# A change to a kernel

A Trainium2 kernel in Tile. Each change is traced through the code before it is run; then its result is given, and at the end why.

## The inputs

From the reference program:

~~~python
D_MODEL = 1024
BATCH = 1
SEQ = 256
DEPTH = 1
HEAD_DIM = 64
ROT_DIM = HEAD_DIM // 4
ROPE_THETA = 500000.0
QBLK = 128
DA_HEADS = 4
DA_V_DIM = 2 * HEAD_DIM
DA_QK_W = DA_HEADS * 2 * HEAD_DIM
DA_V_W = DA_HEADS * DA_V_DIM
DIL_PAIRS = ((128, 1), (512, 4), (2048, 16))
DIL_GROUPS = len(DIL_PAIRS)
DIL_HEADS = 8
DIL_W = DIL_HEADS * HEAD_DIM
IN_COLS = 2 * DA_QK_W + DA_V_W + 3 * DIL_GROUPS * DIL_W + 2 * D_MODEL
N_EXPERTS = 32
TOP_K = 4
D_FF = D_MODEL
SWIGLU_ALPHA = 1.702
SWIGLU_LIMIT = 7.0
MOE_BLK = 128
DN_ALPHA = (2 * DEPTH) ** 0.25
DN_BETA = (8 * DEPTH) ** -0.25
EPS = 1e-5
kernel_name = "hybrid_diffattn_dilated_moe_deepnorm"
_drawn_inputs = setup_inputs
def setup_inputs(seed: int = 0) -> dict:
    key = jax.random.key(seed)
    ks = jax.random.split(key, 24)
    f32 = jnp.float32
    L = DEPTH
    def nrm(k, shape, scale):
        return jax.random.normal(k, shape, f32) * scale
    return {
        "x": nrm(ks[0], (BATCH, SEQ, D_MODEL), 1.0),
        "w_in": nrm(ks[1], (L, D_MODEL, IN_COLS), D_MODEL ** -0.5),
        "b_gate": nrm(ks[2], (L, 2 * D_MODEL), 0.02),
        "lam_q1": nrm(ks[3], (L, HEAD_DIM), 0.1),
        "lam_k1": nrm(ks[4], (L, HEAD_DIM), 0.1),
        "lam_q2": nrm(ks[5], (L, HEAD_DIM), 0.1),
        "lam_k2": nrm(ks[6], (L, HEAD_DIM), 0.1),
        "subln_g": 1.0 + nrm(ks[7], (L, DA_V_DIM), 0.02),
        "w_oa": nrm(ks[8], (L, DA_V_W, D_MODEL), DA_V_W ** -0.5),
        "w_ob": nrm(ks[9], (L, DIL_W, D_MODEL), DIL_W ** -0.5),
        "w_o": nrm(ks[10], (L, D_MODEL, D_MODEL), DN_BETA * D_MODEL ** -0.5),
        "ln1_g": 1.0 + nrm(ks[11], (L, D_MODEL), 0.02),
        "ln1_b": nrm(ks[12], (L, D_MODEL), 0.02),
        "w_router": nrm(ks[13], (L, D_MODEL, N_EXPERTS), D_MODEL ** -0.5),
        "b_router": nrm(ks[14], (L, N_EXPERTS), 0.01),
        "w_gu": nrm(ks[15], (L, N_EXPERTS, D_MODEL, 2 * D_FF), D_MODEL ** -0.5),
        "b_gu": nrm(ks[16], (L, N_EXPERTS, 2 * D_FF), 0.02),
        "w_down": nrm(ks[17], (L, N_EXPERTS, D_FF, D_MODEL), DN_BETA * D_FF ** -0.5),
        "b_down": nrm(ks[18], (L, N_EXPERTS, D_MODEL), 0.02),
        "ln2_g": 1.0 + nrm(ks[19], (L, D_MODEL), 0.02),
        "ln2_b": nrm(ks[20], (L, D_MODEL), 0.02),
    }
def setup_inputs(seed=0):
    import zlib
    import numpy as np
    out = dict(_drawn_inputs(seed))
    spreads = {}
    factors = {'b_gate': 7.744,
     'lam_q1': 4.492,
     'lam_k1': 3.65,
     'lam_q2': 8.0,
     'subln_g': 5.358,
     'b_router': 4.492,
     'b_gu': 8.0,
     'b_down': 6.44,
     'ln2_g': 2.835,
     'ln2_b': 2.949}
    for name, (base, spread) in spreads.items():
        noise = np.random.default_rng([zlib.crc32(name.encode()), seed]).standard_normal(out[name].shape)
        drawn = base * np.exp(spread * noise) if base else spread * noise
        out[name] = __import__('jax').numpy.asarray(drawn.astype(out[name].dtype))
    for name, factor in factors.items():
        out[name] = (out[name] * factor).astype(out[name].dtype)
    return out
~~~

## The kernel

This version passes the check below. Parts that the changes do not touch are left out, as marked.

~~~python
from contextlib import ExitStack
import concourse.bass as bass
import concourse.tile as tile
from concourse import mybir
from concourse._compat import with_exitstack
F32 = mybir.dt.float32
F32R = mybir.dt.float32r
BF = mybir.dt.bfloat16
I32 = mybir.dt.int32
U32 = mybir.dt.uint32
AF = mybir.ActivationFunctionType
OP = mybir.AluOpType
AX = mybir.AxisListType
PSUM = bass.MemoryType.PSUM
T = 256
D = 1024
NE = 32
ALPHA = 2.0 ** 0.25
EPS = 1e-5
# ... lines 20 to 23 left out
NST = 2
C_ID, C_TRI, C_IO0, C_IO1 = 0, 128, 256, 384
# ... lines 26 to 33 stand in the diff
    nc = tc.nc
    def bcast(ap):
        return bass.AP(tensor=ap.tensor, offset=ap.offset, ap=[[0, 128]] + [list(a) for a in ap.ap])
# ... lines 37 to 43 stand in the diff
        nc.sync.dma_start(xt[:, k:k + 2], x_t[:, k:k + 2])
        nc.sync.dma_start(w0[:, k * 512:k * 512 + 1024], wmix[0, :, k * 512:k * 512 + 1024])
    cst = cp.tile([128, NCONST], F32)
    nc.sync.dma_start(cst, consts)
    ident = cst[:, C_ID:C_ID + 128]
    mhalf = cst[:, C_NH:C_NH + 1]
    x1 = xp.tile([128, 2, D], F32)
    def wchunk(i):
        if i == 0:
            return w0
        w = ringa.tile([128, 4096], F32, tag="slot", name="w")
        nc.sync.dma_start(w, wmix[i])
        return w
    tri = cp.tile([128, 128], BF)
    nc.vector.tensor_copy(tri, cst[:, C_TRI:C_TRI + 128])
    ones = cp.tile([128, 128], BF)
    nc.vector.memset(ones, 1.0)
# ... lines 61 to 76 stand in the diff
        nc.scalar.copy(h, src)
        nc.vector.tensor_tensor(l, src, h.bitcast(F32), op=OP.subtract)
    for k in range(8):
        split(xh[:, k], xl[:, k], xt[:, k])
    lsum = cp.tile([128, 4], F32)
    scr = sc.tile([128, 64], F32, tag="ya", name="scr")
    pending = []
    def product(ah, al, w, kk, n, outs):
        def go(k0, first, last):
            wv = w.rearrange("p (k n) -> p k n", k=kk)
            for k in range(kk):
                if k == kk * 3 // 4:
                    while pending:
# ... lines 90 to 92 left out
                    h = ws.tile([128, 512], F32R, tag="wh", name="wh")
                    l = ws.tile([128, 512], F32R, tag="wl", name="wl")
# ... lines 95 to 103 left out
    def proj(i):
        acc = [ps1.tile([128, 512], F32, tag="acc", name="acc", bufs=4) for _ in range(2)]
# ... lines 106 to 108 left out
    def proj_qk(i):
        acc = proj(i)
# ... lines 111 to 127 left out
                p = ps1.tile([128, 4, 128], F32, tag="tp", name="tp", bufs=2)
# ... lines 129 to 133 left out
    def proj_v(i):
        acc = proj(i)
# ... lines 136 to 144 left out
    nc.sync.dma_start(lamt.rearrange("p a d -> p (a d)"), bcast(lam))
    nc.sync.dma_start(slg, bcast(subln))
    va = proj_v(2)
    for j in range(2):
        nc.vector.tensor_tensor_reduce(scr, lamt[:, 2 * j], lamt[:, 2 * j + 1], scale=1.0, scalar=0.0,
                                       op0=OP.mult, op1=OP.add, accum_out=lsum[:, j:j + 1])
    nc.scalar.activation(lsum[:, 0:2], lsum[:, 0:2], AF.Exp)
    nc.vector.tensor_scalar(lsum[:, 2:3], lsum[:, 0:1], lsum[:, 1:2], LAMBDA_INIT, op0=OP.subtract, op1=OP.add)
# ... lines 153 to 160 stand in the diff
        for c in range(2):
            s = ps1.tile([128, 2, T], F32, tag="s", name="s", bufs=2)
            rs = slice(c * 64, c * 64 + 64)
            for t in range(2):
                nc.tensor.matmul(s[:, t], qa[rs, h, t * 128:t * 128 + 128], ka[rs, h, :], start=True, stop=True)
            for t in range(2):
                i = 2 * c + t
                nc.vector.tensor_tensor_reduce(e[:, c, t], s[:, t], msk[:, t, 0:256], scale=1.0, scalar=-3e38,
                                               op0=OP.add, op1=OP.max, accum_out=st[:, i:i + 1])
        nc.vector.tensor_scalar(st[:, 4:8], st[:, 0:4], -0.125, None, op0=OP.mult)
# ... lines 171 to 178 left out
        p = ps1.tile([128, 2, 2, 128], F32, tag="tp", name="tp", bufs=2)
# ... lines 180 to 194 left out
        nc.vector.tensor_scalar(sq[:, 2:4], sq[:, 0:2], 1.0 / 128, EPS, op0=OP.mult, op1=OP.add)
        nc.gpsimd.tensor_tensor(sq[:, 4:6], sq[:, 2:4], mhalf.to_broadcast([128, 2]), op=OP.pow)
        p2 = ps1.tile([128, 2, 128], F32, tag="tp", name="tp", bufs=2)
        for t in range(2):
            nc.vector.scalar_tensor_tensor(ya[:, t], o[:, t], sq[:, 4 + t:5 + t], slg, op0=OP.mult, op1=OP.mult)
            nc.tensor.transpose(p2[:, t], ya[:, t], ident)
        split(yah[:, h], yal[:, h], p2.rearrange("p a b -> p (a b)"))
    qg, kg, vg = [], [], []
    for g in range(3):
# ... lines 204 to 211 stand in the diff
            ts = slice(t * 128, t * 128 + 128)
            ss = [ps1.tile([128, 512], F32, tag="s", name="s", bufs=2) for _ in range(2)]
            for g, cs, ks in ((0, slice(0, 256), slice(0, 256)), (1, slice(256, 384), ts), (2, slice(384, 512), ts)):
                for j in range(2):
                    rs = slice(j * 64, j * 64 + 64)
                    nc.tensor.matmul(ss[j][:, cs], qg[g][rs, c, ts], kg[g][rs, c, ks], start=True, stop=True)
            eT = []
            for j in range(2):
                e = sc.tile([128, 512], F32, tag="e", name="ed", bufs=2)
                st = sc.tile([128, 4], F32, tag="std", name="std", bufs=3)
                nc.vector.tensor_tensor_reduce(e, ss[j], msk[:, t, 256:768], scale=1.0, scalar=-3e38,
                                               op0=OP.add, op1=OP.max, accum_out=st[:, 0:1])
                nc.vector.tensor_scalar(st[:, 1:2], st[:, 0:1], -0.125, None, op0=OP.mult)
                nc.scalar.activation(e, e, AF.Exp, bias=st[:, 1:2], scale=0.125, accum_out=st[:, 2:3])
                nc.vector.reciprocal(st[:, 3:4], st[:, 2:3])
                nc.vector.tensor_scalar(e, e, st[:, 3:4], None, op0=OP.mult)
                p = ps1.tile([128, 4, 128], F32, tag="tp", name="tp", bufs=2)
                for k in range(4):
                    nc.tensor.transpose(p[:, k], e[:, k * 128:k * 128 + 128], ident)
                eT.append(sc.tile([128, 4, 128], F32, tag="pT", name="eT"))
                nc.scalar.copy(eT[j], p)
            for k in range(4):
                v = (vg[0][:, 0], vg[0][:, 1], vg[1][:, t], vg[2][:, t])[k]
                for j in range(2):
# ... lines 236 to 258 stand in the diff
        for k in ks:
            for c in cs:
                h, l = alloc(k, c)
                split(h, l, wv[:, k, c * 512:c * 512 + 512])
                out[k, c] = (h, l)
        return out
    def three(o, ah, al, hl, k, t, first, last):
        ts = slice(t * 128, t * 128 + 128)
        nc.tensor.matmul(o, ah[:, k, ts], hl[0], start=first, stop=False)
        nc.tensor.matmul(o, ah[:, k, ts], hl[1], start=False, stop=False)
        nc.tensor.matmul(o, al[:, k, ts], hl[0], start=False, stop=last)
    def fresh(k, c):
        h = ws.tile([128, 512], F32R, tag="wh", name="wh")
        l = ws.tile([128, 512], F32R, tag="wl", name="wl")
        return h, l
    def accs():
        return [[ps1.tile([128, 512], F32, tag="acc", name="acc", bufs=4) for _ in range(2)] for _ in range(2)]
# ... lines 276 to 283 stand in the diff
            for k in range(4):
                hl = pieces(w, [k], [c], fresh)[k, c]
                for t in range(2):
                    three(acc[t][c], yh, yl, hl, k, t, k == 0, k == 3)
            for t in range(2):
                g = gates[:, t, 2 * b + c]
                nc.vector.scalar_tensor_tensor(g, g, 1.0, acc[t][c], op0=OP.add, op1=OP.mult)
                if b == 1:
                    nc.vector.tensor_tensor(g, g, gates[:, t, c], op=OP.add)
                    p = ps1.tile([128, 4, 128], F32, tag="tp", name="tp", bufs=2)
                    for k in range(4):
                        nc.tensor.transpose(p[:, k], g[:, k * 128:k * 128 + 128], ident)
                    h = mh[:, 4 * c:4 * c + 4, t * 128:t * 128 + 128]
# ... lines 297 to 446 stand in the diff
        e = bass.ds(nc.sync.value_load(idx, min_val=0, max_val=NE - 1), 1)
        return [w[e].rearrange("o p f -> (o p) f") for w in EW]
    def fetch(w, s, n, parts=1):
        for i in range(parts):
            sl = slice(i * n // parts, (i + 1) * n // parts)
            nc.sync.dma_start(w[:, sl], s[:, sl])
    filled = [0]
    def fill():
        i = filled[0]
        filled[0] += 1
        if i >= len(ITEMS):
            return
        if ITEMS[i] == "norm":
            norm_table(i)
            return
        j, c = ITEMS[i]
        if c == 0:
            src[j] = sources(j, order[0:1, j:j + 1] if j >= NST else None)
        n = 4112 if c == 0 else 4096
# ... lines 466 to 490 stand in the diff
                nc.tensor.transpose(p[:, t], og[:, t], ident)
            nc.scalar.copy(ogT, p)
# ... lines 493 to 499 stand in the diff
                for t in range(2):
                    nc.tensor.matmul(p[:, i, 0:n], x1[:, t, (k + i) * 128:(k + i) * 128 + 128], oh[:, t, 0:n],
                                     start=t == 0, stop=t == 1)
# ... lines 503 to 509 stand in the diff
        return bias
    def expert_in(ws_, xg, b, n, act, done):
        g = psg.tile([128, 512], F32, tag="gu", name="gu")
# ... lines 513 to 519 stand in the diff
            if done and k % 4 == 3:
                done()
# ... lines 522 to 537 stand in the diff
            nc.vector.scalar_tensor_tensor(act[:, 4 * n:4 * n + 4], h[:, :, 1], 1.0, sg, op0=OP.add, op1=OP.mult)
        later(2, flip)
    def expert_out(ws_, act, ogT, done):
        d = psg.tile([128, 512], F32, tag="gu", name="dn")
# ... lines 542 to 545 left out
                                 start=k == 0, stop=k == 7)
        for k in range(8):
# ... lines 548 to 554 stand in the diff
                                  for n in range(2)])
    y = psy.tile([128, 2, 2, 512], F32)
    touched = set()
    def add_to_y(lhs, rhs, t, n):
        nc.tensor.matmul(y[:, t, n], lhs, rhs, start=(t, n) not in touched, stop=False, skip_group_check=True)
        touched.add((t, n))
    def cols(a, k, j):
        return [a[:, k + t, j:j + 1] for t in range(2)]
    def io(b):
        return cst[:, C_IO0 + 128 * b:C_IO0 + 128 * b + 128]
    key = cp.tile([128, NE], F32)
    col = cp.tile([NE, 4], F32)
# ... lines 567 to 592 left out
    def sort_b():
# ... lines 594 to 598 left out
    def gates_of_four():
# ... lines 600 to 603 left out
        for t in range(2):
            nc.vector.tensor_scalar(gw[:, t], gw[:, t], gs[:, 4 + t:5 + t], None, op0=OP.mult)
            nc.vector.tensor_tensor(eq[:, t], eq[:, t], gw[:, t][:, :, None].to_broadcast([128, 4, NE]), op=OP.mult)
            nc.vector.tensor_reduce(rg[:, 2 + t], eq[:, t].rearrange("p j e -> p e j"), axis=AX.X, op=OP.add)
    def sort_c():
        p = psm.tile([NE, 4, 128], F32, tag="m", name="prt")
        for j in range(4):
            nc.tensor.transpose(p[:, j], rg[:, j], ident)
        nc.vector.tensor_copy(rgT, p)
    def sort_d():
        p = psm.tile([128, 4, NE], F32, tag="m", name="prs")
        for j in range(4):
# ... lines 616 to 626 stand in the diff
        for m in range(1, 4):
            nc.gpsimd.tensor_scalar(ov[:, 2], ov[:, 0], 64.0 * m, None, op0=OP.is_gt)
            nc.gpsimd.tensor_tensor(ov[:, 1], ov[:, 1], ov[:, 2], op=OP.add)
        nc.gpsimd.memset(cums, 0.0)
        nc.gpsimd.tensor_copy(cums[:, 0, 1:], ov[:, 1])
        for m in range(5):
            s = 1 << m
            a, b = cums[:, m % 2], cums[:, (m + 1) % 2]
            nc.gpsimd.tensor_copy(b[:, 1:1 + s], a[:, 1:1 + s])
# ... lines 636 to 679 stand in the diff
                later(2, lambda t=t, n=n: (add_to_y(rgT[:, 2 + t], bdn[:, n * 512:n * 512 + 512], t, n),
# ... lines 681 to 697 stand in the diff
                residual()
            if n == 1 and j + 1 < NE:
                prepare(j + 1)
        for b in range(nb):
            w6 = [chunks.get((j, c)) for c in range(6)]
            expert_out(w6, acts[b], ogTs[b], fill if b == nb - 1 else None)
    drain()
    lnt = chunks["norm"]
# ... lines 706 to 714 stand in the diff
            nc.vector.tensor_scalar(sel[:, 1], cum[:, 0:NE], cnt, -64.0, op0=OP.subtract, op1=OP.mult)
            nc.vector.tensor_tensor(sel[:, 1], sel[:, 1], cap, op=OP.add)
            for i, row in enumerate([oc[:, 0], sel[:, 1], rgs[:, 0], rgs[:, 1], rgs[:, 2], rgs[:, 3]]):
                nc.vector.tensor_tensor_reduce(sel[:, 2], sel[:, 0], row, scale=1.0, scalar=0.0, op0=OP.mult,
                                               op1=OP.add, accum_out=val[:, i:i + 1])
            nc.vector.tensor_copy(ei, val[:, 0:1])
            for t in range(2):
                nc.vector.tensor_scalar(val[:, 2 + t:3 + t], val[:, 2 + t:3 + t], val[:, 1:2], None, op0=OP.subtract)
            sr = sources(NE, ei[0:1, 0:1])
# ... lines 724 to 739 stand in the diff
            expert_out(w6, act, ogT, None)
            drain()
            nc.vector.tensor_scalar(cnt, cnt, 1.0, None, op0=OP.add)
    for t in range(2):
        stt = cp.tile([128, 2, 6], F32, tag="bns", name="bns", bufs=2)
        mv = cp.tile([128, 4], F32, tag="mv", name="mv", bufs=2)
        for c in range(2):
            nc.vector.bn_stats(stt[:, c], y[:, t, c])
        norm_end(stt, mv)
        hs = [x1[:, t, c * 512:c * 512 + 512] for c in range(2)]
        gb = [(lnt[:, c * 512:c * 512 + 512], lnt[:, D + c * 512:D + c * 512 + 512]) for c in range(2)]
# ... lines 751 to 768 left out
def _layout(inputs):
# ... lines 770 to 789 left out
    bias = inputs["b_gu"][0].reshape(NE, 2, 8, 128).transpose(0, 3, 2, 1).reshape(NE, 128, 16)
# ... lines 791 to 793 left out
    dn = inputs["w_down"][0].reshape(NE, 2, 4, 128, D).transpose(1, 0, 3, 2, 4).reshape(2, NE, 128, 4096)
# ... lines 795 to 802 left out
    c[:, C_IOE:C_IOE + NE] = p[:NE]
# ... lines 804 to 806 left out
    for t in range(2):
        c[:, C_CC + 16 * t:C_CC + 16 * t + 16] = np.concatenate([cos[t], cos[t]], axis=1)
        c[:, C_SS + 16 * t:C_SS + 16 * t + 16] = np.concatenate([-sin[t], sin[t]], axis=1)
    e = np.arange(NE)
    key = (31 - e) + np.where(e < NST, 65536.0 * (NST - e), 0.0)
    c[:, C_KEY:C_KEY + NE] = key
    c[:NE, C_KEYC] = key
# ... lines 814 to 819 stand in the diff
    m = np.full((2, 128, 768), NEG, np.float32)
    q = order.reshape(2, 128, 1)
    k = order.reshape(1, 1, T)
    m[:, :, 0:256][k <= q] = 0.0
    m[:, :, 256:512][(k <= q) & (q - k <= 128)] = 0.0
    ks = order.reshape(2, 1, 128)
    m[:, :, 512:640][(ks <= q) & ((q - ks) % 4 == 0)] = 0.0
    m[:, :, 640:768][(ks <= q) & ((q - ks) % 16 == 0)] = 0.0
    a["masks"] = m.transpose(1, 0, 2)
    return a, order
_ARGS = ["x_tok", "x_t", "wmix", "b_gate", "lam", "subln", "ln", "lnc", "w_r", "b_r", "wg0", "wg1", "wg2", "wg3", "wd0",
         "wd1", "b_down", "consts", "masks"]
def kernel(**inputs):
# ... lines 833 to 838 left out
    for name in _ARGS:
        a = np.ascontiguousarray(laid[name])
        arrays[f"in_{name}_dram"] = a
        args.append(nc.dram_tensor(f"in_{name}_dram", a.shape, mybir.dt.from_np(a.dtype), kind="ExternalInput").ap())
    args.append(nc.dram_tensor("out_0_dram", (2, 128, D), F32, kind="ExternalOutput").ap())
# ... lines 844 to 850 left out
~~~

## The check

Each version is built for the chip and then run in the instruction-level simulator with its race detector on. The run must end, and the outputs must be finite and agree with the reference within bounds. A version can fail by a data race, a semaphore race, a deadlock, NaN or inf, wrong values, a read of memory that it has not written, or a refusal by the build. The simulator fills memory that was never written with NaN and refuses most reads of bytes that still belong to an earlier tile. Tile gives a tile its slot at its first write; tiles of one tag take their slots in the order in which the code first writes them, while other ready work may be reordered; a deadlock over slots is found when the kernel is built.

## Change 1, to the kernel above

~~~diff
--- before.py
+++ after.py
@@ -26,8 +26,8 @@
 C_CC, C_SS = 512, 544
 C_KEY, C_POS, C_CAP = 576, 608, 640
 C_KEYC, C_ECOL = 672, 673
-C_NH, C_IOE, C_FOLD = 674, 675, 707
-NCONST = 739
+C_NH, C_IOE, C_FOLD, C_ONE = 674, 675, 707, 739
+NCONST = 740
 @with_exitstack
 def layer(ctx: ExitStack, tc: tile.TileContext, x_tok, x_t, wmix, b_gate, lam, subln, ln, lnc, w_r, b_r,
           wg0, wg1, wg2, wg3, wd0, wd1, b_down, consts, masks, out):
@@ -37,7 +37,7 @@
     cp = ctx.enter_context(tc.tile_pool(name="cp", bufs=1, side="left"))
     ringa = ctx.enter_context(tc.tile_pool(name="ringa", bufs=3, side="left"))
     xp = ctx.enter_context(tc.tile_pool(name="xp", bufs=1, side="right"))
-    wk0 = ctx.enter_context(tc.tile_pool(name="wk0", bufs=1, side="right"))
+    gp = ctx.enter_context(tc.tile_pool(name="gp", bufs=1, side="right"))
     xt = ringa.tile([128, 8, T], F32, tag="slot", name="xt")
     w0 = ringa.tile([128, 4096], F32, tag="slot", name="w")
     for k in range(0, 8, 2):
@@ -61,16 +61,17 @@
     mix = ExitStack()
     att = ExitStack()
     mp = mix.enter_context(tc.tile_pool(name="mp", bufs=1, side="right"))
-    ws = mix.enter_context(tc.tile_pool(name="ws", bufs=3, side="right"))
+    ws = mix.enter_context(tc.tile_pool(name="ws", bufs=4, side="right"))
     ap = att.enter_context(tc.tile_pool(name="ap", bufs=1, side="left"))
     sc = att.enter_context(tc.tile_pool(name="sc", bufs=2, side="left"))
     ps1s = ExitStack()
     ps1 = ps1s.enter_context(tc.tile_pool(name="ps1", bufs=1, space=PSUM))
     msk = ap.tile([128, 2, 768], F32)
-    bc = mp.tile([128, 2, D], F32, tag="bc", name="bgate")
-    wr = mp.tile([128, 8, NE], F32, tag="wr", name="wr")
+    wr = mp.tile([128, 8, NE], F32, name="wr")
     brow = mp.tile([128, NE], F32, name="brow")
+    csr = mp.tile([128, NE], F32, name="csr")
     wrg = mp.tile([128, 8, NE], F32, name="wrg")
+    bc = mp.tile([128, D], F32, tag="bc", name="bgate")
     xh = mp.tile([128, 8, T], F32R, tag="ah", name="xh")
     xl = mp.tile([128, 8, T], F32R, tag="al", name="xl")
     def split(h, l, src):
@@ -153,8 +154,11 @@
     neglam = lsum[:, 3:4]
     nc.vector.tensor_scalar(neglam, lsum[:, 2:3], -1.0, None, op0=OP.mult)
     nc.vector.tensor_scalar(slg, slg, 1.0 - LAMBDA_INIT, None, op0=OP.mult)
-    yah = mp.tile([128, 4, T], F32R, tag="yah", name="yah")
-    yal = mp.tile([128, 4, T], F32R, tag="yal", name="yal")
+    g0 = gp.tile([128, 4112], F32, tag="g0", name="g0")
+    g1 = gp.tile([128, 4112], F32, tag="g1", name="g1")
+    gates = g0[:, 0:4096].rearrange("p (t g n) -> p t g n", t=2, g=4)
+    yah, yal, ybh, ybl = [g1[:, i * 1024:i * 1024 + 1024].bitcast(F32R).rearrange("p (k n) -> p k n", k=4)
+                          for i in range(4)]
     for h in range(4):
         e = sc.tile([128, 2, 2, T], F32, tag="e", name="e", bufs=2)
         st = sc.tile([128, 16], F32, tag="st", name="st")
@@ -204,8 +208,6 @@
         qg.append(proj_qk(3 + 3 * g))
         kg.append(proj_qk(4 + 3 * g))
         vg.append(proj_v(5 + 3 * g))
-    ybh = mp.tile([128, 4, T], F32R, tag="ybh", name="ybh")
-    ybl = mp.tile([128, 4, T], F32R, tag="ybl", name="ybl")
     for c in range(4):
         o = ps1.tile([128, 2, 128], F32, tag="acc", name="o", bufs=4)
         for t in range(2):
@@ -236,23 +238,23 @@
                     nc.tensor.matmul(o[j * 64:j * 64 + 64, t], v[:, c * 128 + j * 64:c * 128 + j * 64 + 64], eT[j][:, k],
                                      start=k == 0, stop=k == 3)
         split(ybh[:, c], ybl[:, c], o.rearrange("p a b -> p (a b)"))
-    gates = mp.tile([128, 2, 4, 512], F32, tag="gates", name="gates")
-    nc.sync.dma_start(bc.rearrange("p a d -> p (a d)"), bcast(b_gate))
+    nc.sync.dma_start(bc, bcast(b_gate[0:D]))
     nc.sync.dma_start(x1, x_tok)
     nc.sync.dma_start(wr, w_r)
     lncol = cp.tile([128, 2, 8], F32, name="lncol")
     nc.sync.dma_start(lncol, lnc)
     nc.sync.dma_start(brow, bcast(b_r))
     nc.gpsimd.tensor_tensor(wrg, wr, lncol[:, 0][:, :, None].to_broadcast([128, 8, NE]), op=OP.mult)
-    def proj_gate(g):
+    def proj_gate(g, bc):
         acc = proj(12 + g)
         for t in range(2):
-            nc.vector.tensor_tensor(gates[:, t, g], acc[t], bc[:, g // 2, (g % 2) * 512:(g % 2) * 512 + 512],
+            nc.vector.tensor_tensor(gates[:, t, g], acc[t], bc[:, (g % 2) * 512:(g % 2) * 512 + 512],
                                     op=OP.add)
             nc.scalar.activation(gates[:, t, g], gates[:, t, g], AF.Tanh, scale=0.5)
     att.close()
     ringb = ExitStack()
     ringbp = ringb.enter_context(tc.tile_pool(name="ringb", bufs=4, side="left", reuse_waits="tile"))
+    wk0 = ringb.enter_context(tc.tile_pool(name="wk0", bufs=1, side="left", reuse_waits="tile"))
     def pieces(w, ks, cs, alloc):
         wv = w.rearrange("p (k n) -> p k n", k=4)
         out = {}
@@ -276,8 +278,11 @@
     mh = mp.tile([128, 8, T], F32R, tag="ah", name="mh")
     ml = mp.tile([128, 8, T], F32R, tag="al", name="ml")
     for b, (yh, yl) in enumerate(((yah, yal), (ybh, ybl))):
-        proj_gate(2 * b)
-        proj_gate(2 * b + 1)
+        if b:
+            bc = mp.tile([128, D], F32, tag="bc", name="bgate")
+            nc.sync.dma_start(bc, bcast(b_gate[D:]))
+        proj_gate(2 * b, bc)
+        proj_gate(2 * b + 1, bc)
         acc = accs()
         w = wchunk(16 + b)
         for c in range(2):
@@ -297,150 +302,23 @@
                     nc.scalar.activation(h, p, AF.Copy, scale=0.5)
                     nc.vector.scalar_tensor_tensor(ml[:, 4 * c:4 * c + 4, t * 128:t * 128 + 128], p, 0.5,
                                                    h.bitcast(F32), op0=OP.mult, op1=OP.subtract)
-    lnt = mp.tile([128, 2, D], F32, tag="bc", name="ln1t")
-    nc.sync.dma_start(lnt.rearrange("p a d -> p (a d)"), bcast(ln[0].rearrange("a d -> (a d)")))
-    p = ps1.tile([128, NE], F32, tag="s", name="bw", bufs=2)
+    p = ps1.tile([128, 2, NE], F32, tag="s", name="bw", bufs=2)
     for k in range(8):
-        nc.tensor.matmul(p, lncol[:, 1, k:k + 1].to_broadcast([128, 128]), wr[:, k], start=k == 0, stop=k == 7)
-    nc.vector.tensor_tensor(brow, brow, p, op=OP.add)
-    acc = accs()
-    w = wchunk(18)
-    for k in range(4):
-        for c in range(2):
-            hl = pieces(w, [k], [c], fresh)[k, c]
-            for t in range(2):
-                three(acc[t][c], mh, ml, hl, k, t, k == 0, False)
-    w = wchunk(19)
-    w3h = mp.tile([128, 4, 2, 512], F32R, tag="gates", name="w3h")
-    w3l = [mp.tile([128, 2, 512], F32R, tag=n, name="w3l") for n in ("yah", "yal", "ybh", "ybl")]
-    hls = pieces(w, range(4), range(2), lambda k, c: (w3h[:, k, c], w3l[k][:, c]))
-    for t in range(2):
-        for c in range(2):
-            for k in range(4):
-                three(acc[t][c], mh, ml, hls[k, c], 4 + k, t, False, k == 3)
-    lg = cp.tile([128, 2, NE], F32)
-    top = cp.tile([128, 2, 8], F32)
-    tix = cp.tile([128, 2, 8], U32)
-    tixf = cp.tile([128, 2, 4], F32)
-    eq = mp.tile([128, 2, 4, NE], F32, tag="wr", name="eq")
-    mkb = cp.tile([128, 2, NE], BF)
-    io32 = cst[:, C_IOE:C_IOE + NE]
-    pr = ps1.tile([128, 2, NE], F32, tag="s", name="pr", bufs=2)
-    rg = cp.tile([128, 4, NE], F32)
-    oh0 = wk0.tile([128, 2, 64 * NST], F32, name="oh0")
-    xg0 = wk0.tile([128, 8, 64 * NST], F32, name="xg0")
-    def normed(t, c):
-        if c == 0:
-            mvs[t] = (cp.tile([128, 2, 6], F32, tag="bns", name="bns", bufs=2),
-                      cp.tile([128, 4], F32, tag="mv", name="mv", bufs=2))
-        zs = x1[:, t, c * 512:c * 512 + 512]
-        nc.vector.scalar_tensor_tensor(zs, zs, ALPHA, acc[t][c], op0=OP.mult, op1=OP.add)
-        nc.vector.bn_stats(mvs[t][0][:, c], zs)
-    def norm_end(stt, mv):
-        nc.vector.bn_aggr(mv[:, 0:2], stt)
-        nc.vector.tensor_scalar(mv[:, 2:3], mv[:, 1:2], EPS, None, op0=OP.add)
-        nc.gpsimd.tensor_tensor(mv[:, 3:4], mv[:, 2:3], mhalf, op=OP.pow)
-    def norm_rows(t):
-        norm_end(*mvs[t])
-        for c in range(2):
-            z = x1[:, t, c * 512:c * 512 + 512]
-            nc.vector.tensor_scalar(z, z, mvs[t][1][:, 0:1], mvs[t][1][:, 3:4], op0=OP.subtract, op1=OP.mult)
-    def flip_rows(t):
-        out = []
-        for c in range(2):
-            p = ps1.tile([128, 4, 128], F32, tag="tp", name="tp", bufs=2)
-            for k in range(4):
-                nc.tensor.transpose(p[:, k], x1[:, t, (4 * c + k) * 128:(4 * c + k) * 128 + 128], ident)
-            zT = ws.tile([128, 4, 128], F32, tag="wl" if t else "wh", name="zT")
-            nc.scalar.copy(zT, p)
-            out.append(zT)
-        return out
-    def logits(t, zT):
-        lt = ps1.tile([128, 128], F32, tag="s", name="lt", bufs=2)
-        for c in range(2):
-            for k in range(4):
-                nc.tensor.matmul(lt[32 * k:32 * k + 32, :], wrg[:, 4 * c + k], zT[c][:, k], start=c == 0, stop=c == 1)
-        lts = ws.tile([128, 128], F32, tag="lts", name="lts", bufs=1)
-        nc.scalar.copy(lts, lt)
-        lp = ps1.tile([128, NE], F32, tag="tp", name="lp", bufs=2)
-        nc.tensor.matmul(lp, lts, cst[:, C_FOLD:C_FOLD + NE], start=True, stop=True)
-        return lp
-    def top4(t, lp):
-        nc.vector.tensor_tensor(lg[:, t], lp, brow, op=OP.add)
-        nc.vector.max(top[:, t], lg[:, t])
-        nc.vector.max_index(tix[:, t], top[:, t], lg[:, t])
-        nc.vector.tensor_copy(tixf[:, t], tix[:, t, 0:4])
-        nc.vector.tensor_tensor(eq[:, t], io32[:, None, :].to_broadcast([128, 4, NE]),
-                                tixf[:, t][:, :, None].to_broadcast([128, 4, NE]), op=OP.is_equal)
-        with nc.allow_low_precision("zeros and ones"):
-            nc.vector.tensor_reduce(mkb[:, t], eq[:, t].rearrange("p j e -> p e j"), axis=AX.X, op=OP.add)
-    def ranks(t):
-        if t:
-            nc.tensor.matmul(pr[:, 1], ones, mkb[:, 0], start=True, stop=False)
-        nc.tensor.matmul(pr[:, t], tri, mkb[:, t], start=not t, stop=True)
-        nc.vector.scalar_tensor_tensor(rg[:, t], pr[:, t], 1.0, mkb[:, t], op0=OP.add, op1=OP.mult)
-        for j in range(NST):
-            nc.vector.tensor_scalar(oh0[:, t, j * 64:j * 64 + 64], cst[:, C_IO0:C_IO0 + 64], rg[:, t, j:j + 1], None,
-                                    op0=OP.is_equal)
-    def first_rows(t):
-        for k in range(8):
-            nc.tensor.matmul(xg0p[k // 4][:, k % 4], x1[:, t, k * 128:k * 128 + 128], oh0[:, t],
-                             start=t == 0 and k % 4 == 0, stop=t == 1, skip_group_check=True)
-    def first_out():
-        for k in range(8):
-            g, b = lncol[:, 0, k:k + 1], lncol[:, 1, k:k + 1]
-            if k % 2:
-                nc.scalar.activation(xg0[:, k], xg0p[k // 4][:, k % 4], AF.Identity, bias=b, scale=g)
-            else:
-                nc.vector.tensor_scalar(xg0[:, k], xg0p[k // 4][:, k % 4], g, b, op0=OP.mult, op1=OP.add)
-    mvs = {}
-    man = ExitStack()
-    man.enter_context(tc.manual_schedule())
-    if True:
-        normed(0, 0)
-        normed(0, 1)
-        norm_rows(0)
-        normed(1, 0)
-        normed(1, 1)
-        norm_rows(1)
-        zT = flip_rows(0)
-        lp = logits(0, zT)
-        top4(0, lp)
-        zT = flip_rows(1)
-        lp = logits(1, zT)
-        xg0p = [ps1.tile([128, 4, 128], F32, tag="acc", name="xgp0", bufs=4) for _ in range(2)]
-        ranks(0)
-        first_rows(0)
-        top4(1, lp)
-        ranks(1)
-        first_rows(1)
-        first_out()
-    ps1s.close()
-    pb = ExitStack()
-    psm = pb.enter_context(tc.tile_pool(name="psm", bufs=2, space=PSUM, reuse_waits="tile"))
-    psg = pb.enter_context(tc.tile_pool(name="psg", bufs=2, space=PSUM, reuse_waits="tile"))
-    psy = pb.enter_context(tc.tile_pool(name="psy", bufs=1, space=PSUM, reuse_waits="tile"))
-    waiting = []
-    def step(f):
-        f()
-        for d in waiting:
-            d[0] -= 1
-        while waiting and waiting[0][0] <= 0:
-            waiting.pop(0)[1]()
-    def later(delay, f):
-        waiting.append([delay, f])
-    def drain():
-        while waiting:
-            waiting.pop(0)[1]()
+        nc.tensor.matmul(p[:, 0], lncol[:, 1, k:k + 1].to_broadcast([128, 128]), wr[:, k], start=k == 0, stop=k == 7)
+    for k in range(8):
+        nc.tensor.matmul(p[:, 1], cst[:, C_ONE:C_ONE + 1].to_broadcast([128, 128]), wrg[:, k], start=k == 0,
+                         stop=k == 7)
+    nc.vector.tensor_tensor(brow, brow, p[:, 0], op=OP.add)
+    nc.vector.tensor_copy(csr, p[:, 1])
     EW = [wg0, wg1, wg2, wg3, wd0, wd1]
-    SLOTS = [ringbp] * 4 + [ringa] * 3 + ["c"] * 2
+    B, A, C0, C1, DD = (ringbp, "slot"), (ringa, "slot"), (gp, "g0"), (gp, "g1"), (None, "slot")
+    SLOTS = [B, B, B, B, A, C0, C1, A, A, DD]
     ITEMS = [(j, c) for j in range(NE) for c in range(6)]
     ITEMS.insert(6 * (NE - 1), "norm")
     chunks, src = {}, {}
     def slot(i, n):
-        pool = SLOTS[i % len(SLOTS)]
-        w = (ringcp if pool == "c" else pool).tile([128, n], F32, tag="slot", name="w")
-        return w
+        pool, tag = SLOTS[i % len(SLOTS)]
+        return (pool or ringd).tile([128, n], F32, tag=tag, name="w")
     def sources(j, idx):
         if j < NST:
             return [e[j] for e in EW]
@@ -466,25 +344,175 @@
         w = slot(i, n)
         fetch(w, src[j][c], n, 4 if j == NE - 1 and c > 3 else 1)
         chunks[j, c] = w
+    acc = accs()
+    w = wchunk(18)
+    w19 = wchunk(19)
+    for _ in range(len(SLOTS) - 1):
+        fill()
+    for k in range(4):
+        for c in range(2):
+            hl = pieces(w, [k], [c], fresh)[k, c]
+            for t in range(2):
+                three(acc[t][c], mh, ml, hl, k, t, k == 0, False)
+    for k in range(4):
+        hl = pieces(w19, [k], [0], fresh)[k, 0]
+        for t in range(2):
+            three(acc[t][0], mh, ml, hl, 4 + k, t, False, k == 3)
+    lg = mp.tile([128, 2, NE], F32, name="lg")
+    lgs = mp.tile([128, 2, NE], F32, name="lgs")
+    top = cp.tile([128, 2, 8], F32)
+    tix = cp.tile([128, 2, 8], U32)
+    tixf = cp.tile([128, 2, 4], F32)
+    mkb = cp.tile([128, 2, NE], BF)
+    io32 = cst[:, C_IOE:C_IOE + NE]
+    rg = cp.tile([128, 4, NE], F32)
+    eq = mp.tile([128, 2, 4, NE], F32, name="eq")
+    zT0 = mp.tile([128, 2, 4, 128], F32, tag="bc", name="zT0")
+    oh0 = wk0.tile([128, 2, 64 * NST], F32, name="oh0")
+    xg0 = [wk0.tile([128, 2, 64 * NST], F32, name=f"xg0{k}") for k in range(4)]
+    mvs = [(cp.tile([128, 2, 6], F32, tag="bns", name="bns", bufs=2),
+            cp.tile([128, 5], F32, tag="mv", name="mv", bufs=2)) for _ in range(2)]
+    def normed(t, c):
+        zs = x1[:, t, c * 512:c * 512 + 512]
+        nc.vector.scalar_tensor_tensor(zs, zs, ALPHA, acc[t][c], op0=OP.mult, op1=OP.add)
+        nc.vector.bn_stats(mvs[t][0][:, c], zs)
+    def norm_end(stt, mv):
+        nc.vector.bn_aggr(mv[:, 0:2], stt)
+        nc.vector.tensor_scalar(mv[:, 2:3], mv[:, 1:2], EPS, None, op0=OP.add)
+        nc.gpsimd.tensor_tensor(mv[:, 3:4], mv[:, 2:3], mhalf, op=OP.pow)
+    def norm_shift(t, mv):
+        nc.vector.scalar_tensor_tensor(mv[:, 4:5], mv[:, 0:1], -1.0, mv[:, 3:4], op0=OP.mult, op1=OP.mult)
+        nc.vector.scalar_tensor_tensor(lgs[:, t], csr, mv[:, 4:5], brow, op0=OP.mult, op1=OP.add)
+    def norm_rows(t):
+        mv = mvs[t][1]
+        for c in range(2):
+            z = x1[:, t, c * 512:c * 512 + 512]
+            nc.scalar.activation(z, z, AF.Identity, bias=mv[:, 4:5], scale=mv[:, 3:4])
+    def flip_rows(t, c):
+        p = ps1.tile([128, 4, 128], F32, tag="tp", name="tp", bufs=2)
+        for k in range(4):
+            nc.tensor.transpose(p[:, k], x1[:, t, (4 * c + k) * 128:(4 * c + k) * 128 + 128], ident)
+        zT = ws.tile([128, 4, 128], F32, tag="wh", name="zT") if c else zT0[:, t]
+        nc.scalar.copy(zT, p)
+        return zT
+    def logits(lt, zT, c):
+        for k in range(4):
+            nc.tensor.matmul(lt[32 * k:32 * k + 32, :], wrg[:, 4 * c + k], zT[:, k], start=c == 0, stop=c == 1)
+    def logits_end(lt):
+        lts = ws.tile([128, 128], F32, tag="lts", name="lts", bufs=2)
+        nc.scalar.copy(lts, lt)
+        lp = ps1.tile([128, NE], F32, tag="tp", name="lp", bufs=2)
+        nc.tensor.matmul(lp, lts, cst[:, C_FOLD:C_FOLD + NE], start=True, stop=True)
+        return lp
+    def top4(t, lp):
+        nc.vector.scalar_tensor_tensor(lg[:, t], lp, mvs[t][1][:, 3:4], lgs[:, t], op0=OP.mult, op1=OP.add)
+        nc.vector.max(top[:, t], lg[:, t])
+        nc.vector.max_index(tix[:, t], top[:, t], lg[:, t])
+        nc.vector.tensor_copy(tixf[:, t], tix[:, t, 0:4])
+        nc.vector.tensor_tensor(eq[:, t], io32[:, None, :].to_broadcast([128, 4, NE]),
+                                tixf[:, t][:, :, None].to_broadcast([128, 4, NE]), op=OP.is_equal)
+        with nc.allow_low_precision("zeros and ones"):
+            nc.vector.tensor_reduce(mkb[:, t], eq[:, t].rearrange("p j e -> p e j"), axis=AX.X, op=OP.add)
+    def ranks(t):
+        if t:
+            nc.tensor.matmul(pr[:, 1], ones, mkb[:, 0], start=True, stop=False)
+        nc.tensor.matmul(pr[:, t], tri, mkb[:, t], start=not t, stop=True)
+        nc.vector.scalar_tensor_tensor(rg[:, t], pr[:, t], 1.0, mkb[:, t], op0=OP.add, op1=OP.mult)
+        for j in range(NST):
+            nc.vector.tensor_scalar(oh0[:, t, j * 64:j * 64 + 64], cst[:, C_IO0:C_IO0 + 64], rg[:, t, j:j + 1], None,
+                                    op0=OP.is_equal)
+    def first_rows(t, ks):
+        for k in ks:
+            nc.tensor.matmul(xg0p[k // 2][:, k % 2], x1[:, t, k * 128:k * 128 + 128], oh0[:, t],
+                             start=t == 0 and k % 2 == 0, stop=t == 1, skip_group_check=True)
+    def first_out(i):
+        for u in range(2):
+            k = 2 * i + u
+            g, b = lncol[:, 0, k:k + 1], lncol[:, 1, k:k + 1]
+            if i % 2:
+                nc.scalar.activation(xg0[i][:, u], xg0p[i][:, u], AF.Identity, bias=b, scale=g)
+            else:
+                nc.vector.tensor_scalar(xg0[i][:, u], xg0p[i][:, u], g, b, op0=OP.mult, op1=OP.add)
+    man = ExitStack()
+    man.enter_context(tc.manual_schedule())
+    hls = pieces(w19, range(4), [1], fresh)
+    lt = [ps1.tile([128, 128], F32, tag="s", name="lt", bufs=2) for _ in range(2)]
+    normed(0, 0)
+    normed(1, 0)
+    for k in range(4):
+        three(acc[0][1], mh, ml, hls[k, 1], 4 + k, 0, False, k == 3)
+    logits(lt[0], flip_rows(0, 0), 0)
+    zTb = flip_rows(1, 0)
+    normed(0, 1)
+    norm_end(*mvs[0])
+    norm_shift(0, mvs[0][1])
+    for k in range(2):
+        three(acc[1][1], mh, ml, hls[k, 1], 4 + k, 1, False, k == 3)
+    logits(lt[1], zTb, 0)
+    zTa = flip_rows(0, 1)
+    for k in range(2, 4):
+        three(acc[1][1], mh, ml, hls[k, 1], 4 + k, 1, False, k == 3)
+    logits(lt[0], zTa, 1)
+    normed(1, 1)
+    norm_end(*mvs[1])
+    lp0 = logits_end(lt[0])
+    logits(lt[1], flip_rows(1, 1), 1)
+    norm_rows(0)
+    top4(0, lp0)
+    norm_shift(1, mvs[1][1])
+    lp1 = logits_end(lt[1])
+    norm_rows(1)
+    pr = ps1.tile([128, 2, NE], F32, tag="s", name="pr", bufs=2)
+    xg0p = [ps1.tile([128, 2, 128], F32, tag="acc", name="xgp0", bufs=4) for _ in range(4)]
+    ranks(0)
+    top4(1, lp1)
+    first_rows(0, range(4))
+    ranks(1)
+    first_rows(0, range(4, 8))
+    for i in range(4):
+        first_rows(1, [2 * i, 2 * i + 1])
+        first_out(i)
+    ps1s.close()
+    pb = ExitStack()
+    psy = pb.enter_context(tc.tile_pool(name="psy", bufs=1, space=PSUM, reuse_waits="tile"))
+    psm = pb.enter_context(tc.tile_pool(name="psm", bufs=2, space=PSUM, reuse_waits="tile"))
+    psg = pb.enter_context(tc.tile_pool(name="psg", bufs=2, space=PSUM, reuse_waits="tile"))
+    mix.close()
+    ex = ExitStack()
+    ringd = ex.enter_context(tc.tile_pool(name="ringd", bufs=1, side="right", reuse_waits="tile"))
+    wk = ex.enter_context(tc.tile_pool(name="wk", bufs=1, side="right", reuse_waits="tile"))
+    waiting = []
+    def step(f):
+        f()
+        for d in waiting:
+            d[0] -= 1
+        while waiting and waiting[0][0] <= 0:
+            waiting.pop(0)[1]()
+    def later(delay, f):
+        waiting.append([delay, f])
+    def drain():
+        while waiting:
+            waiting.pop(0)[1]()
     def norm_table(i):
-        w = slot(i, 2 * D)
+        w = slot(i, 2 * D + 512)
         chunks["norm"] = w
-        lrow = wk.tile([4, 512], F32, tag="gt", name="lrow", bufs=2)
-        nc.scalar.dma_start(lrow, ln[1])
-        def part(i):
-            p = psm.tile([128, 512], F32, tag="m", name="lnp")
-            nc.tensor.matmul(p, ident[0:4, i:i + 1].to_broadcast([4, 128]), lrow, start=True, stop=True)
-            nc.scalar.copy(w[:, i * 512:i * 512 + 512], p)
+        nc.sync.dma_start(w[0:4, 2 * D:], ln[1])
+    def spread(lrow, i):
+        p = psm.tile([128, 512], F32, tag="m", name="lnp")
+        nc.tensor.matmul(p, ident[0:4, i:i + 1].to_broadcast([4, 128]), lrow, start=True, stop=True)
+        return p
+    def norm_spread():
+        w = chunks["norm"]
         for i in range(4):
-            later(2, lambda i=i: part(i))
+            later(3, lambda i=i: nc.scalar.copy(w[:, i * 512:i * 512 + 512], spread(w[0:4, 2 * D:], i)))
     def onehot(rank, io, oh):
         for t in range(2):
             nc.vector.tensor_scalar(oh[:, t], io[:, 0:64], rank[t], None, op0=OP.is_equal)
     def weighted(rank, gate, io):
-        og = wk.tile([128, 2, 128], F32, tag="og", name="og", bufs=2)
+        og = wk.tile([128, 2, 128], F32, tag="og", name="og")
         for t in range(2):
             nc.vector.tensor_scalar(og[:, t], io, rank[t], gate[t], op0=OP.is_equal, op1=OP.mult)
-        ogT = wk.tile([128, 2, 128], F32, tag="ogT", name="ogT", bufs=3)
+        ogT = wk.tile([128, 2, 128], F32, tag="ogT", name="ogT", bufs=2)
         def flip():
             p = psm.tile([128, 2, 128], F32, tag="m", name="ogp")
             for t in range(2):
@@ -493,7 +521,7 @@
         later(2, flip)
         return ogT
     def gather(oh, n):
-        xg = wk.tile([128, 8, 128], F32, tag="xg", name="xg", bufs=3)
+        xg = wk.tile([128, 8, 128], F32, tag="xg", name="xg", bufs=2)
         def half(k):
             p = psm.tile([128, 4, 128], F32, tag="m", name="xgp")
             for i in range(4):
@@ -503,7 +531,7 @@
             nc.vector.tensor_copy(xg[:, k:k + 4, 0:n], p[:, :, 0:n])
         later(1, lambda: half(0))
         later(1, lambda: half(4))
-        return xg
+        return lambda k: xg[:, k]
     def bias_of(ws_):
         bias = cp.tile([128, 16], F32, tag="bgu", name="bgu", bufs=3)
         nc.gpsimd.tensor_copy(bias, ws_[0][:, 4096:4112])
@@ -513,7 +541,7 @@
         def pair(k):
             w = ws_[2 * n + k // 4][:, (k % 4) * 1024:(k % 4) * 1024 + 1024]
             for u in range(2):
-                nc.tensor.matmul(g[u * 64:u * 64 + 64, :], xg[:, k, b * 64:b * 64 + 64], w[:, u * 512:u * 512 + 512],
+                nc.tensor.matmul(g[u * 64:u * 64 + 64, :], xg(k)[:, b * 64:b * 64 + 64], w[:, u * 512:u * 512 + 512],
                                  start=k == 0, stop=k == 7)
         for k in range(8):
             step(lambda: pair(k))
@@ -522,16 +550,16 @@
         return g
     def expert_in_end(bias, g, n, act):
         bias = bias[:, 8 * n:8 * n + 8].rearrange("p (c u) -> p c u", u=2)
-        gt = wk.tile([128, 512], F32, tag="gt", name="gt", bufs=2)
+        gt = wk.tile([128, 512], F32, tag="gt", name="gt", bufs=3)
         nc.scalar.copy(gt, g)
         def flip():
             p = psm.tile([128, 4, 2, 64], F32, tag="m", name="gup")
             for c in range(4):
                 nc.tensor.transpose(p[:, c].rearrange("p u s -> p (u s)"), gt[:, c * 128:c * 128 + 128], ident)
-            h = wk.tile([128, 4, 2, 64], F32, tag="h", name="h", bufs=2)
+            h = wk.tile([128, 4, 2, 64], F32, tag="h", name="h")
             nc.vector.tensor_tensor(h, p, bias[:, :, :, None].to_broadcast([128, 4, 2, 64]), op=OP.add)
             nc.vector.tensor_scalar(h[:, :, 0], h[:, :, 0], 7.0, None, op0=OP.min)
-            sg = wk.tile([128, 4, 64], F32, tag="sg", name="sg", bufs=2)
+            sg = wk.tile([128, 4, 64], F32, tag="sg", name="sg")
             nc.scalar.activation(sg, h[:, :, 0], AF.Sigmoid, scale=1.702)
             nc.vector.tensor_scalar(h[:, :, 1], h[:, :, 1], 7.0, -7.0, op0=OP.min, op1=OP.max)
             nc.vector.tensor_tensor(sg, sg, h[:, :, 0], op=OP.mult)
@@ -548,7 +576,7 @@
             step(lambda: pair(k))
             if done and k % 4 == 3:
                 done()
-        dn = wk.tile([128, 512], F32, tag="dn", name="ds_", bufs=2)
+        dn = wk.tile([128, 512], F32, tag="gt", name="ds_", bufs=3)
         nc.scalar.copy(dn, d)
         for t in range(2):
             later(2, lambda t=t: [add_to_y(ogT[n * 64:n * 64 + 64, t], dn[n * 64:n * 64 + 64, :], t, n)
@@ -616,11 +644,16 @@
             nc.tensor.matmul(p[:, j], rgT[:, j], perm, start=True, stop=True)
         nc.vector.tensor_copy(rgs, p)
     def scale_rows():
-        for t in range(2):
-            for c in range(2):
-                h = slice(c * 512, c * 512 + 512)
-                nc.vector.tensor_tensor(x1[:, t, h], x1[:, t, h], lnt[:, 0, h], op=OP.mult)
-                nc.vector.tensor_tensor(x1[:, t, h], x1[:, t, h], lnt[:, 1, h], op=OP.add)
+        lrow = wk.tile([4, 512], F32, tag="gt", name="lrow", bufs=3)
+        nc.sync.dma_start(lrow, ln[0])
+        def part(c, i):
+            p = spread(lrow, 2 * i + c)
+            for t in range(2):
+                z = x1[:, t, c * 512:c * 512 + 512]
+                nc.vector.tensor_tensor(z, z, p, op=(OP.mult, OP.add)[i])
+        for c in range(2):
+            for i in range(2):
+                later(3, lambda c=c, i=i: part(c, i))
     def overflow():
         nc.gpsimd.tensor_tensor(ov[:, 0], oc[:, 1], cap, op=OP.subtract)
         nc.gpsimd.tensor_scalar(ov[:, 1], ov[:, 0], 0.0, None, op0=OP.is_gt)
@@ -636,44 +669,31 @@
             nc.gpsimd.tensor_tensor(b[:, 1 + s:], a[:, 1 + s:], a[:, 1:1 + NE - s], op=OP.add)
         nc.gpsimd.tensor_copy(nov, cum[:, NE:NE + 1])
         nc.gpsimd.memset(cnt, 0.0)
-    for _ in range(7):
-        fill()
+    bdn = wk.tile([NE, D], F32, tag="xg", name="bdn", bufs=2)
+    nc.sync.dma_start(bdn, b_down)
     gates_of_four()
     later(1, sort_a)
-    later(2, sort_b)
-    later(2, sort_c)
-    later(2, sort_d)
-    w6 = [chunks[0, c] for c in range(6)]
-    bias0 = bias_of(w6)
-    psum0 = expert_in(w6, xg0, 0, 0, None, None)
-    assert not waiting
+    later(4, sort_b)
+    later(1, sort_c)
+    later(3, sort_d)
     scale_rows()
     overflow()
-    mix.close()
-    ex = ExitStack()
-    ringcp = ex.enter_context(tc.tile_pool(name="ringc", bufs=2, side="right", reuse_waits="tile"))
-    wk = ex.enter_context(tc.tile_pool(name="wk", bufs=2, side="right", reuse_waits="tile"))
-    fill()
-    fill()
-    fill()
     fill()
     blocks = [(j, b) for j, (_, nb) in enumerate(SCHED) for b in range(nb)]
-    place = {(j, 0): (xg0, j) for j in range(NST)}
+    place = {(j, 0): (lambda k: xg0[k // 2][:, k % 2], j) for j in range(NST)}
     def prepare(j):
         for b in range(SCHED[j][1]):
             if (j, b) not in place:
                 i = blocks.index((j, b))
                 two = blocks[i:i + 2]
-                oh = wk.tile([128, 2, 128], F32, tag="oh", name="oh", bufs=2)
+                oh = wk.tile([128, 2, 128], F32, tag="oh", name="oh")
                 for i, (jj, bb) in enumerate(two):
                     onehot(cols(rgs, 0, jj), io(bb), oh[:, :, i * 64:i * 64 + 64])
                 xg = gather(oh, 64 * len(two))
                 for i, jb in enumerate(two):
                     place[jb] = (xg, i)
     def residual():
-        bdn = wk.tile([NE, D], F32, tag="xg", name="bdn", bufs=3)
-        nc.scalar.dma_start(bdn, b_down)
-        aid = wk.tile([128, 128], F32, tag="og", name="aid", bufs=2)
+        aid = wk.tile([128, 128], F32, tag="oh", name="aid")
         nc.vector.tensor_scalar(aid, ident, ALPHA, None, op0=OP.mult)
         for t in range(2):
             for n in range(2):
@@ -681,17 +701,16 @@
                                            add_to_y(aid, x1[:, t, n * 512:n * 512 + 512], t, n)))
     for j, (_, nb) in enumerate(SCHED):
         w6 = [chunks.get((j, c)) for c in range(6)]
-        acts = [wk.tile([128, 8, 64], F32, tag="act", name="act", bufs=3) for _ in range(nb)]
+        acts = [wk.tile([128, 8, 64], F32, tag="act", name="act", bufs=2) for _ in range(nb)]
         ogTs = []
-        bias = bias_of(w6) if j else bias0
+        bias = bias_of(w6)
+        if j == NE - 1:
+            norm_spread()
         for n in range(2):
             for b in range(nb):
                 xg, i = place[j, b]
                 w6 = [chunks.get((j, c)) for c in range(6)]
-                if (j, n) == (0, 0):
-                    expert_in_end(bias, psum0, n, acts[b])
-                else:
-                    expert_in_end(bias, expert_in(w6, xg, i, n, acts[b], fill if b == nb - 1 else None), n, acts[b])
+                expert_in_end(bias, expert_in(w6, xg, i, n, acts[b], fill if b == nb - 1 else None), n, acts[b])
                 if n == 0:
                     ogTs.append(weighted(cols(rgs, 0, j), cols(rgs, 2, j), io(b)))
             if n == 0 and j == 1:
@@ -706,9 +725,9 @@
     n_over = nc.values_load(nov[0:1, 0:1], min_val=0, max_val=48)
     with tc.If(n_over > 0):
         with tc.For_i(0, n_over, 1):
-            sel = wk.tile([128, 3, NE], F32, tag="sel", name="sel", bufs=1)
-            val = wk.tile([128, 8], F32, tag="val", name="val", bufs=1)
-            ei = wk.tile([128, 1], I32, tag="ei", name="ei", bufs=1)
+            sel = wk.tile([128, 3, NE], F32, tag="og", name="sel")
+            val = cp.tile([128, 8], F32, tag="val", name="val")
+            ei = cp.tile([128, 1], I32, tag="ei", name="ei")
             nc.vector.tensor_scalar(sel[:, 0], cum[:, 1:], cnt, None, op0=OP.is_gt)
             nc.vector.tensor_scalar(sel[:, 1], cum[:, 0:NE], cnt, None, op0=OP.is_le)
             nc.vector.tensor_tensor(sel[:, 0], sel[:, 0], sel[:, 1], op=OP.mult)
@@ -724,16 +743,16 @@
             w6 = []
             for c in range(6):
                 n = 4112 if c == 0 else 4096
-                w = slot(len(SLOTS) - 2 + c, n)
+                w = slot((0, 1, 2, 3, 4, 7)[c], n)
                 fetch(w, sr[c], n)
                 w6.append(w)
-            oh = wk.tile([128, 2, 128], F32, tag="oh", name="oh", bufs=2)
+            oh = wk.tile([128, 2, 128], F32, tag="oh", name="oh")
             rank = [val[:, 2 + t:3 + t] for t in range(2)]
             onehot(rank, io(0), oh[:, :, 0:64])
             ogT = weighted(rank, [val[:, 4 + t:5 + t] for t in range(2)], io(0))
             xg = gather(oh, 64)
             drain()
-            act = wk.tile([128, 8, 64], F32, tag="act", name="act", bufs=3)
+            act = wk.tile([128, 8, 64], F32, tag="act", name="act", bufs=2)
             bias = bias_of(w6)
             for n in range(2):
                 expert_in_end(bias, expert_in(w6, xg, 0, n, act, None), n, act)
@@ -814,6 +833,7 @@
     c[:NE, C_ECOL] = e
     c[:, C_POS:C_POS + NE] = [r for r, _ in SCHED]
     c[:, C_NH] = -0.5
+    c[:, C_ONE] = 1.0
     c[:, C_FOLD:C_FOLD + NE] = p[:, None] % NE == p[None, :NE]
     c[:, C_CAP:C_CAP + NE] = [64 * n for _, n in SCHED]
     a["consts"] = c
~~~

### Trace

1. The diff, hunk by hunk.
 - Constants: `C_ONE` = 739, `NCONST` = 740.
 - Pools: `gp` (right side) replaces `wk0`; `ws` goes to 4 buffers; `wr` and `eq` get their own tags; `csr` is new; `bc` is halved.
 - `g0` and `g1`: two 4112-column tiles holding `gates` and the four y halves.
 - Gate bias: loaded in two halves; `proj_gate` takes `bc`.
 - `wk0` moves to the left side, behind `ringb`.
 - Router: `csr` column sums; logits from unnormalised rows.
 - Ring: ten-entry `SLOTS`; nine `fill()` calls ahead of the last mix products.
 - Manual section: rewritten; `xg0p` becomes four tiles.
 - `mix.close()` moves up, ahead of the gate and sort code.
 - `norm_table`, `spread`, `norm_spread`, `scale_rows`: table rows through PSUM tag `m`.
 - Expert tags: fewer buffers for `xg`, `oh`, `og`, `ogT`, `act`, `h`, `sg`; `dn` shares `gt`.
 - Start of the expert phase: the early `expert_in(w6, xg0, ...)` and `assert not waiting` go; `overflow()` now directly follows the `later(...)` calls.
 - Overflow loop: `sel` under `og`; `val`, `ei` in `cp`; slots 0, 1, 2, 3, 4, 7.

2. Constants and column sums. `c[:, C_ONE] = 1.0` fills column 739 of 740. The second eight matmuls sum `wrg` into `p[:, 1]`. Their `start` clears the bank's written bits, and the Trainium skill's PSUM page says that clears bits, not data, so the finished `p[:, 0]` stays. Closed.

3. Gate bias. Groups 0, 1 use `b_gate[0:D]` and groups 2, 3 use `b_gate[D:]`, both at `(g % 2) * 512`. The second `bgate` is written after the last use of the first. Then `zT0` (2·4·128 words) fits the same 4096 bytes. Closed.

4. Router algebra. `mv[:, 4:5]` is minus mean times the inverse deviation; `lgs = csr * mv4 + brow`; `lg = lp * mv3 + lgs`. This is the normalised logit. Does any transpose see normalised rows? `flip_rows(0, 1)` precedes `norm_rows(0)` and `flip_rows(1, 1)` precedes `norm_rows(1)`. `top4` takes one PSUM tensor, `lp`, which is legal on VectorE.

5. `ws` in the manual section. `hls` holds four `wh` slots. `zTa` needs `hls[0, 1]` free; its last reader, `acc[1][1]` at k = 0, comes earlier. `flip_rows(1, 1)` needs `hls[1, 1]`, last read at k = 1, also earlier. Tag `s`: `lt[0]`, `lt[1]`, then `pr` after `logits_end(lt[0])`. Tag `tp`: `lp1` comes after `top4(0, lp0)`. No cycle.

6. `first_rows`. For each two-k tile, `start` is set only at t = 0 with k even; the odd k finds clear bits and overwrites; t = 1 adds. One tile per bank. Correct.

7. Ring. Items 0 to 8 take B×4, A, C0, C1, A, A. Item 9 takes DD. The fill after chunk m issues item m + 10: item 10 after chunk 0 (both B), item 14 after chunk 4 (both A), item 16 after chunk 6 (both C1). `norm` is item 186, slot 6, after chunk 176. The last, item 192, is slot 2, after 182. All match. Item 8 waits for `w19`, whose last reads are in the manual section. Could that form a cycle? Those reads need no later SP transfer in the printed lines; how the builder treats the boundary is not shown.

8. Reduced tags. `aid` under `oh`: its four uses are queued at j = 1, n = 0 and leave during n = 1, before `prepare(2)`. `bdn` under `xg` is read by the same entries, so the second gather finds it free. `og` empties within two steps. `act`, `ogT` and `oh` at their new counts are safe if no position has three blocks; `SCHED` is left out.

9. `eq`. It is in `mp`, yet `gates_of_four()` reads and writes it after `mix.close()`. Before the change that call preceded the close. Are the bytes taken first? `ringd` covers about the first 16 KiB of the region. `bdn` is issued before `gates_of_four()`, in an `xg` slot, while `eq` is the last of the visible `mp` tags, and whether its bytes fall in `ringd` or in an `xg` slot depends on how the right-side pools are laid out. The other `xg` slot is written only by a later gather, and `ringd` only by the `fill()` that follows. Whether the builder accepts a tile of a closed pool is not shown. Open.

10. Deferred sort. The new order is:
 `gates_of_four()`, `later(1, sort_a)`, `later(4, sort_b)`, `later(1, sort_c)`, `later(3, sort_d)`, `scale_rows()`, `overflow()`, `fill()`.
 `later` only does `waiting.append([delay, f])`. Entries run from `step` or `drain`, and the first `step` is in `expert_in` of j = 0. At step 1 `sort_a` runs; at step 4 `sort_b`, `sort_c`, `sort_d` and the four `part` calls run. Item 12, the first that needs `order`, is issued in n = 1 of j = 0, after step 12. So the loads and the scaling come late enough.

11. Does `overflow()` also wait? It is called directly, and its first line is `nc.gpsimd.tensor_tensor(ov[:, 0], oc[:, 1], cap, op=OP.subtract)`. Nothing in the queue has run by then. Before the change, `psum0 = expert_in(w6, xg0, 0, 0, None, None)` supplied eight steps, enough for all four sort functions, and `assert not waiting` confirmed it ahead of `overflow()`. Both lines are removed.

12. Who writes `oc`? The writing line is left out (567 to 598 or 600 to 603). Its uses tell its content. `oc[:, 1]` is compared with `cap`, which is 64 times the blocks of each schedule position, so it holds counts in sorted order. `oc[:, 0]` gives the expert number copied into `ei` for a position. Both are results of the sort. `sort_c` and `sort_d`, printed, write only `rgT` and `rgs`, which leaves `sort_a` or `sort_b`, both queued. Could `gates_of_four` write it? Its visible part builds gates in `rg[:, 2 + t]`, and it runs before any sorting.

13. Could dependency tracking defer the read? Tile derives read-after-write edges from accesses traced earlier. Here the read is traced first, so the later write becomes a write-after-read. The GpSimd subtraction would read `oc` while no instruction has written it. The same early values would go through `ov` and `cums` into `nov`, the trip count.

14. Remaining places. `norm_spread` reads `w[0:4, 2 * D:]` and writes columns below 2048, with no overlap. In the overflow loop `sel` is finished before `weighted` writes `og`, and slots 0–4 and 7 avoid `g1`, which holds the norm table. SBUF: ringa 49344, ringb 65792, wk0 5120, xp 8192, gp 32896, plus ringd 16384 and wk 25600, is 203328 bytes of about 212,800. That leaves about 9,500 for `cp`, whose full list is left out.

15. Ranking. The fault met on every schedule is `overflow()` reading `oc` ahead of the queued sort that produces it: a read of memory never written. The closed-pool use of `eq` is a second, less certain danger of the same kind. Only an unseen writer of `oc` outside the sort would rescue the version, and its content argues against that. The forecast is a failure by reading unwritten memory.

Verdict before the run: it reads memory that it has not written, or goes out of bounds (chance of passing: 14 in 100).

### Result

The version read memory that it had not written, or went out of bounds.

~~~text
RuntimeError: Attempt to read data for sbuf tensor oc_2875 (id: 508) accessed memory that's uninitialized
~~~

## Trying a fix

Steps 10 to 12 found this fault: `oc_2875` is the `oc` that `overflow()` reads while the sort is still queued. A repair must trace that read after the sort function that writes `oc`; queueing `overflow` behind all four keeps the deferral that the change introduced.

~~~diff
--- before.py
+++ after.py
@@ -678,5 +678,5 @@
     later(3, sort_d)
     scale_rows()
-    overflow()
+    later(1, overflow)
     fill()
     blocks = [(j, b) for j, (_, nb) in enumerate(SCHED) for b in range(nb)]
~~~

The queue leaves in order, so `overflow` runs at step 4, behind `sort_d` and the four table parts, and long before `n_over` is loaded. It takes no PSUM or new SBUF. The remaining risk is a fault hidden until now: `eq` is used after `mix.close()`, and the later waits of the ring have not been run. A pass is more likely than not. Chance of passing: 74 in 100.

The patched version passed the check.

The pass confirms that `overflow` queued behind `sort_d` reads an `oc` that has been written; the patched version was not run on a chip. The patch cures the fault and keeps the deferred sort. It traces `overflow` behind all four sort functions and the four table parts. The line that writes `oc` is left out, so the pass does not show which sort function writes it, or that every one of them has to come first. The use of `eq` after `mix.close()` passed unchanged, so no second place had to be mended for this check.

## Why change 1 failed

The rule comes from the code: `later` only appends an entry, so a function called directly that itself runs no `step` or `drain` is traced ahead of all that is still queued. An edge from writer to reader exists only when the writer is traced first.

The earlier kernel protected the call with the eight steps of `psum0 = expert_in(w6, xg0, 0, 0, None, None)`, and `assert not waiting` checked that the queue was empty.

A chip would be harmed too, by the code (not run): leftover bytes in `oc` would pass on into `nov`, the trip count of the overflow loop.

The trace in hindsight. Steps 10 and 11 decided it, and they hold: the queue was run by hand, and the direct call was found ahead of it. Step 12 rested on left-out lines: the writer of `oc` was inferred from how `oc` is used, and the runs agree with the inference. Step 9's doubt, `eq` used after `mix.close()`, stands unchanged in the patched version, so builder and simulator accept it there. The same pass settles, for this check, the doubts left open about the `w19` wait in step 7, the three-block case in step 8 and the space for `cp` in step 14.

To carry over. When a change turns calls that had been flushed at once into queued ones, or removes the work that emptied the queue, check each direct call that follows for reads of what the queued functions write, and for writes to what they read or write.
